# A change to a kernel

A Trainium2 kernel in raw Bass. Each change is traced through the code before it is run; then its result is given, and at the end why.

## The inputs

From the reference program:

~~~python
D_MODEL = 1024
BATCH = 1
SEQ = 1024
DEPTH = 1
DEC_BATCH = 8
DEC_SEQ = 8
PAST_LEN = 2048
PAGE_SIZE = 128
HEAD_DIM = 64
A_WIDTH = D_MODEL // 2
N_HEADS_A = A_WIDTH // HEAD_DIM
IDX_HEADS = 4
IDX_DIM = 64
IDX_SCALE = (IDX_HEADS * IDX_DIM) ** -0.5
ATT_SCALE = HEAD_DIM ** -0.5
TOPK_MAX = 256
Q_BLOCK = 128
REL_BUCKETS = 32
REL_MAX_DIST = 128
HEAD_B = 64
B_WIDTH = D_MODEL // 2
N_HEADS_B = B_WIDTH // HEAD_B
D_DECAY = 64
D_AAA = 64
D_GATE = 128
GN_EPS = 64e-5
D_FF = 4 * D_MODEL
RMS_EPS = 1e-6
RWKV_SPLIT = (B_WIDTH, D_DECAY, B_WIDTH, B_WIDTH, D_AAA, D_GATE)
RWKV_COLS = 3 * B_WIDTH + D_DECAY + D_AAA + D_GATE
RWKV_OFF = 3 * A_WIDTH + IDX_HEADS * IDX_DIM + IDX_DIM + IDX_HEADS
SPLIT_SIZES = (A_WIDTH, A_WIDTH, A_WIDTH, IDX_HEADS * IDX_DIM, IDX_DIM, IDX_HEADS, RWKV_COLS, D_MODEL, D_MODEL)
N_COLS = RWKV_OFF + RWKV_COLS + 2 * D_MODEL
kernel_name = 'hybrid_dsa_rwkv7_gated_step'
~~~

The reference program's inputs, by name, type and shape:

~~~text
x_prompt: float32 [1, 1024, 1024]
x_sample: float32 [8, 8, 1024]
cache_k: float32 [160, 128, 8, 64]
cache_v: float32 [160, 128, 8, 64]
cache_idx_k: float32 [160, 128, 64]
state_wkv: float32 [8, 8, 64, 64]
state_shift: float32 [8, 1024]
page_table: int32 [8, 16]
rel_bias: float32 [32, 8]
norm_mix: float32 [1024]
w_in: float32 [1024, 5700]
rwkv_mu: float32 [1792]
rwkv_w0: float32 [512]
rwkv_w2: float32 [64, 512]
rwkv_a0: float32 [512]
rwkv_a2: float32 [64, 512]
rwkv_g2: float32 [128, 512]
rwkv_k_k: float32 [512]
rwkv_k_a: float32 [512]
rwkv_r_k: float32 [8, 64]
rwkv_ln_w: float32 [512]
rwkv_ln_b: float32 [512]
w_branch_a: float32 [512, 1024]
w_branch_b: float32 [512, 1024]
w_out: float32 [1024, 1024]
norm_mlp: float32 [1024]
w_mlp_in: float32 [1024, 4096]
w_mlp_out: float32 [4096, 1024]
norm_final: float32 [1024]
~~~

## The kernel

This version passes the check below. Parts that the changes do not touch are left out, as marked.

~~~python
import itertools
from contextlib import ExitStack
import concourse.bass as bass
import numpy as np
from concourse import mybir
F32 = mybir.dt.float32
BF16 = mybir.dt.bfloat16
I32 = mybir.dt.int32
ALU = mybir.AluOpType
ACT = mybir.ActivationFunctionType
AX = mybir.AxisListType
ds = bass.ds
D = 1024
KO = D // 128
# ... lines 15 to 17 left out
NT = TP + TS
# ... lines 19 to 22 left out
HP = HA // 2
IH = 4
TOPK = 256
FF = 4 * D
# ... lines 27 to 32 left out
CH = [(0, 384), (384, 384), (768, 320)]
CHX = [(0, 384), (384, 384), (768, 328)]
class Prog:
    def __init__(self, nc, stack):
        self.nc, self.stack = nc, stack
        self.used = set()
# ... lines 39 to 43 left out
    def sb(self, name, shape, dt=F32, stack=None):
        return (stack or self.stack).enter_context(self.nc.sbuf_tensor(self._name(name), shape, dt))
    def ps(self, name, shape, stack):
        return stack.enter_context(self.nc.psum_tensor(self._name(name), shape, F32))
    def sem(self, name):
        self.sems.append(self.counts.enter_context(self.nc.semaphore(self._name(name))))
        return self.sems[-1]
    def stage(self, program, *args, **kw):
        self.sems = []
        with ExitStack() as self.counts:
            program(self.nc, self, *args, **kw)
            with self.nc.Block() as block:
                @block.sync
                def _(sp):
                    for s in self.sems:
                        sp.sem_clear(s)
    def dram(self, name, shape, dt=F32):
        return self.nc.dram_tensor(name, shape, dt, kind="Internal").ap()
class Chain:
    def __init__(self, eng, sem):
        self.eng, self.sem, self.n, self.seen = eng, sem, 0, 0
    def mark(self, ins):
        self.n += 1
        ins.then_inc(self.sem, 1)
# ... lines 68 to 71 left out
    def done(self, ins):
        self.mark(ins)
        self.wait()
# ... lines 75 to 80 left out
    p.ones = p.sb("ones", [128, 128])
# ... lines 82 to 101 left out
    own = ExitStack()
    xn = p.sb("x_rows", [128, 2, D], stack=own)
    ps = p.ps("xT_ps", [128, 2, 2, 512], own)
    x_in = [p.sem(f"x_in{b}") for b in range(2)]
    turned, kept = p.sem("x_turned"), p.sem("xT_kept")
    moved = [p.sem("x_moved_by_act"), p.sem("x_moved_by_dve")]
    xt_d = p.xt_d.rearrange("k p t -> p k t")
# ... lines 109 to 113 left out
            def load(n, b):
                sp.dma_start(xn[:, b, :], xp[ds(n * 128, 128), :]).then_inc(x_in[b], 16)
# ... lines 116 to 147 left out
        def evacuate(eng, copy, half):
            def one(n, b, rows):
                eng.wait_ge(turned, n + 1)
                src = ps[:, b, half, :].rearrange("p (k t) -> p k t", k=4)[:, :, 0:rows]
                copy(p.hT[:, half * 4:half * 4 + 4, ds(n * 128, rows)], src).then_inc(moved[half], 1)
            with eng.Fori(0, 4) as i:
                for b in range(2):
                    one(i * 2 + b, b, 128)
            one(8, 0, TS + NB)
        @block.scalar
        def _(act):
            evacuate(act, nc.scalar.copy, 0)
        @block.vector
        def _(dve):
            evacuate(dve, nc.vector.tensor_copy, 1)
def norm_t(nc, p, x, gain, out=None):
    own = ExitStack()
    out = x if out is None else out
    sq = p.sb("squares", [128, 4, 384], stack=own)
    rs = p.sb("rstd", [128, 3, 384], stack=own)
    ps = p.ps("sumsq_ps", [128, 3, 512], own)
    g = p.sb("gain", [128, KO], stack=own)
    eps = p.sb("eps", [128, 1], stack=own)
    g_in, squared, summed, rooted, chain = (p.sem(n) for n in ("gain_in", "squared", "summed", "rooted", "norm_chain"))
    with own, nc.Block() as block:
        @block.sync
        def _(sp):
            with nc.allow_non_contiguous_dma(reason="one gain per channel"):
                sp.dma_start(g[:, :], gain.rearrange("(k p) -> p k", p=128)).then_inc(g_in, 16)
        @block.gpsimd
        def _(pool):
            nc.gpsimd.memset(eps[:, :], 1e-6).then_inc(g_in, 1)
# ... lines 180 to 194 left out
        def _(pe):
            n = 0
            for c, (t0, w) in enumerate(CH):
                for k in range(KO):
                    pe.wait_ge(squared, n + 1)
                    nc.tensor.matmul(ps[:, c, 0:w], p.ones[:, :], sq[:, n % 4, 0:w], start=(k == 0),
                                     stop=(k == KO - 1)).then_inc(summed, 1)
                    n += 1
# ... lines 203 to 215 left out
    SLOTS = 4
    def __init__(self, nc, p, own, tag, chunks):
        self.nc, self.p, self.chunks = nc, p, chunks
        self.w = p.sb(f"w_{tag}", [128, self.SLOTS, KO * 128], stack=own)
        self.ps = p.ps(f"ps_{tag}", [128, 2, 3, 512], own)
        self.w_in = [p.sem(f"w_in_{tag}{s}") for s in range(self.SLOTS)]
        self.made = p.sem(f"made_{tag}")
        self.taken = [p.sem(f"taken_{tag}{s}") for s in range(2)]
    @staticmethod
    def nth(n, of=1, more=0):
        if isinstance(n, int):
            return n // of + more
        i, per, c = n
        return i * (per // of) + (c // of + more)
# ... lines 230 to 238 left out
        for c0, src in parts:
# ... lines 240 to 242 left out
    def multiply(self, pe, n, rhs, width=128, slices=KO, extra=0, last_slice=None):
# ... lines 244 to 249 left out
        for c, (t0, m) in enumerate(self.chunks):
# ... lines 251 to 256 left out
    def evacuate(self, eng, n, one):
        eng.wait_ge(self.made, self.nth(n, 1, 1))
        s = self.place(n) % 2
        for c, (t0, m) in enumerate(self.chunks):
            ins = one(c, self.ps[:, s, c, 0:m], slice(t0, t0 + m))
            if c == len(self.chunks) - 1:
                ins.then_inc(self.taken[s], 1)
class Keeper:
    def __init__(self, nc, p, own, tag, dense):
        self.nc, self.p, self.d = nc, p, dense
        self.stage = p.sb(f"stage_{tag}", [128, 2, NTX], stack=own)
        self.copied = p.sem(f"copied_{tag}")
        self.stored = [p.sem(f"stored_{tag}{b}") for b in range(2)]
    def keep(self, act, n, block, rows=128):
# ... lines 271 to 274 left out
        for c, (t0, m) in enumerate(d.chunks):
# ... lines 276 to 282 left out
    own = ExitStack()
# ... lines 284 to 287 left out
        def _(sp):
            for n in range(2):
                d.load(sp, n, (0, w_in[:, W_QI + n * 128:W_QI + n * 128 + 128]))
            d.load(sp, 2, (0, w_in[:, W_KI:W_KI + 68]))
        @block.tensor
        def _(pe):
            for n in range(3):
                d.multiply(pe, n, p.hT, 128 if n < 2 else 68)
        @block.scalar
        def _(act):
            for n in range(3):
                keeper.keep(act, n, B_QI + n, 128 if n < 2 else 68)
            act.wait_ge(keeper.stored[0], 32)
            act.wait_ge(keeper.stored[1], 16)
# ... lines 302 to 327 left out
    own = ExitStack()
# ... lines 329 to 335 left out
    dotted, relued, added, turned, rows_made, chain, stored = (
        p.sem(n) for n in ("dotted", "relued", "added", "kw_turned_s", "kw_rows", "score_chain", "idxk_stored"))
# ... lines 338 to 341 left out
        def _(sp):
            sp.dma_start(qi[:, :, :], p.proj[B_QI:B_QI + 2, :, 0:NT].rearrange("b p t -> p b t")).then_inc(ins_q, 16)
            for e in range(2):
                sp.dma_start(ki[64 * e:64 * e + 64, :], p.proj[B_KI, 0:64, 0:NT]).then_inc(ins_k, 16)
            sp.dma_start(kw[:, :], p.proj[B_KI, 0:68, 0:NT]).then_inc(ins_w, 16)
            sp.wait_ge(rows_made, 3)
            sp.dma_start(idxk_prompt.rearrange("b (i q) d -> q (b i) d", q=128), kn[:, 0:NI, 0:64]).then_inc(stored, 16)
            sp.dma_start(idxk_sample.rearrange("b t d -> (b t) d"), kn[0:TS, NI, 0:64]).then_inc(stored, 16)
            sp.wait_ge(stored, 32)
# ... lines 351 to 375 left out
        def _(act):
            for u, (i, h) in enumerate(units):
                act.wait_ge(dotted, u + 1)
                if u >= 4:
                    act.wait_ge(added, u - 3)
                m, n = (128, (i + 1) * 128) if i < NI else (TS, TS)
                nc.scalar.activation(rel[0:m, u % 4, 0:n], dots[0:m, u % 3, 0:n], ACT.Relu).then_inc(relued, 1)
# ... lines 383 to 415 left out
    own = ExitStack()
    pt = p.sb("page_ids", [1, NB * NPG], I32, stack=own)
    pages = p.sb("idx_pages", [128, 2, NPG * 64], stack=own)
    kt = p.sb("idx_keys_T", [128, 2, TP], stack=own)
# ... lines 420 to 427 left out
    page_in = [[p.sem(f"idx_page_in{b}_{by}") for by in ("sp", "act")] for b in range(2)]
    turned, kt_made, staged, dotted, weighed, summed, backed, kept, chain = (p.sem(n) for n in (
        "pages_turned", "kt_made", "qw_staged", "past_dotted", "past_weighed", "past_summed", "scores_backed",
        "scores_kept", "past_chain"))
    def load(eng, odd, b, s):
        for g in range(odd, NPG, 2):
            page = eng.value_load(pt[0:1, ds(b * NPG + g, 1)], min_val=0, max_val=cache_idx_k.shape[0] - 1)
            eng.dma_start(pages[:, s, g * 64:g * 64 + 64], cache_idx_k[ds(page, 1), :, :].rearrange("a p d -> (a p) d"))\
                .then_inc(page_in[s][odd], 16)
# ... lines 437 to 546 left out
    own = ExitStack()
# ... lines 548 to 563 left out
    bias = p.ps("bias_ps", [128, 2, 512], own)
    nb_in, nb_wide, nb_made, nb_sub, nb_kept = (p.sem("nb_" + n) for n in ("in", "wide", "made", "sub", "kept"))
    h_kept = p.sem("h_kept")
    chain, s_mask, m_kept = (p.sem(n) for n in ("select_chain", "sample_masked", "mask_kept"))
# ... lines 568 to 713 left out
def rwkv(nc, p, a, wkv_prompt, wkv_sample, const_d):
    own = ExitStack()
    w_in = a["w_in"]
    def sb(name, shape, dt=F32):
        return p.sb(name, shape, dt, stack=own)
    _, at = rwkv_constants()
# ... lines 720 to 722 left out
    low = sb("lora_in", [128, NTX])
    gd = sb("gate_in", [128, NTX])
    mul = sb("mu_lora", [128, 2])
# ... lines 726 to 735 left out
    mm = sb("chunk_middle", [128, NC])
# ... lines 737 to 739 left out
    kt, bt = dif[1], dif[0]
# ... lines 741 to 745 left out
    rows = sb("k_b_v_rows", [128, 4, 3, 128])
# ... lines 747 to 767 left out
    PB, XB, LO, HI = (4, 6), (5, 7), 2, 5
# ... lines 769 to 782 left out
    S = {n: p.sem("rw_" + n) for n in (*ROUND, "once_in", "lora_act", "lora_dve", "pool", "dve", "h_in", "gate_made",
                                       "gate_kept")}
    gate_w = [p.sem(f"rw_gate_w{b}") for b in range(2)]
    gate_out = [p.sem(f"rw_gate_out{b}") for b in range(2)]
    HS = [slice(64 * h, 64 * h + 64) for h in range(2)]
    Q = [slice(32 * q, 32 * q + 32) for q in range(4)]
# ... lines 789 to 795 left out
    with own, nc.Block() as block:
# ... lines 797 to 1174 left out
        def _(act):
# ... lines 1176 to 1271 left out
            for i in range(HP):
# ... lines 1273 to 1313 left out
                for c_, (t0, w) in enumerate(CH):
                    act.wait_ge(S["gn_var"], i * 3 + (3 if c_ == 0 else c_ + 1))
                    nc.scalar.activation(nrm[:, t0:t0 + w], B[:, LO + c_, 0:w], ACT.Sqrt, bias=eps_gn[:, 0:1],
                                         scale=1.0 / 64).then_inc(S["gn_root"], 1)
# ... lines 1318 to 1322 left out
        def _(dve):
# ... lines 1324 to 1389 left out
            def keep_x(i, L, l):
# ... lines 1391 to 1398 left out
                elif l < LV - 1:
                    to = xx[:, L, :, :, :].rearrange("p a n c -> p (a n) c")
# ... lines 1401 to 1550 left out
BUCKETS, MAX_DIST = 32, 128
NE, NW = 383, 384
SCALE = DH ** -0.5
def bucket_one_hot():
# ... lines 1555 to 1558 left out
    one = (np.arange(BUCKETS)[:, None] == b[None, :]).astype(np.float32)
    return np.ascontiguousarray(one[:, ::-1])
def weave(*streams):
    ahead = [[next(s), n, s] for n, s in enumerate(streams)]
    while ahead:
        first = min(ahead)
# ... lines 1565 to 1571 left out
def attention(nc, p, k_prompt, v_prompt, k_sample, v_sample, cache_k, cache_v, page_table):
    own = ExitStack()
    def sb(name, shape, dt=F32):
        return p.sb(name, shape, dt, stack=own)
# ... lines 1576 to 1599 left out
    T = p.ps("turn_ps", [128, 512], own)
# ... lines 1601 to 1604 left out
    OS, BK = M[:, 0:128], M[:, 128:256]
# ... lines 1606 to 1616 left out
    S = {n: p.sem("at_" + n) for n in names}
    k_in = [p.sem(f"at_k_in{j}") for j in range(2)]
    v_in = [p.sem(f"at_v_in{j}") for j in range(NQ)]
    HS = [slice(64 * h, 64 * h + 64) for h in range(2)]
# ... lines 1621 to 1628 left out
    with own, nc.Block() as block:
# ... lines 1630 to 1707 left out
        def _(pe):
# ... lines 1709 to 1713 left out
            def logits(G, n):
# ... lines 1715 to 1719 left out
                Q = i * NCH + P_BEFORE[t] + n
# ... lines 1721 to 1822 left out
            def sample_values(b, q_):
# ... lines 1824 to 1831 left out
                for g in range(q_ * QP, min(q_ * QP + QP, NPG + 1)):
                    for c in range(HP):
                        right = vp[:, g, c * 128:c * 128 + 128] if g < NPG else vn[:, c * 128:c * 128 + 128]
# ... lines 1835 to 1873 left out
        def _(act):
# ... lines 1875 to 1882 left out
            def keep_turned(i, key):
                n = i * NTURN + number[key]
                act.wait_ge(S["turned"], n + 1)
                if key[0] in "vk":
                    a = min(4, NI + 1 - 4 * key[1])
                    w = 128 if key[1] < 2 else TS
                    rows = vr if key[0] == "v" else kr
# ... lines 1890 to 1892 left out
                    dst, src = rows[0:w, 4 * key[1]:4 * key[1] + a, :], T[0:w, 0:a * 128]
                    src = src.rearrange("p (a c) -> p a c", a=a)
                else:
# ... lines 1896 to 1901 left out
                    dst, src = pt[:, m % 8, 0:w], T[:, 0:w]
# ... lines 1903 to 1932 left out
            def keep_keys():
                for J in range(NB * NQ):
                    b, j = divmod(J, NQ)
                    for c in (1, 3):
# ... lines 1937 to 1940 left out
                        nc.scalar.copy(ktb[:, J % 2, c, :], KT[:, 1, :]).then_inc(S["kt_act"], 1)
            def probs():
# ... lines 1943 to 1945 left out
                nc.scalar.copy(vn[0:TS, :], X[0:TS, :]).then_inc(S["vn_made"], 1)
# ... lines 1947 to 1960 left out
        def _(dve):
# ... lines 1962 to 1971 left out
            def keep_chunk(G, n, h):
# ... lines 1973 to 1975 left out
                Q = i * NCH + P_BEFORE[t] + n
# ... lines 1977 to 1996 left out
                last = mx[:, h, 0:1]
                if len(cut) == 3:
                    ch.done(V.tensor_scalar(mx[:, h, 3:4], mx[:, h, 1:2], mx[:, h, 2:3], None, ALU.max))
                    last = mx[:, h, 3:4]
                elif len(cut) == 2:
                    last = mx[:, h, 1:2]
                V.tensor_scalar(ng[:, s:s + 1], mx[:, h, 0:1], last, -1.0, ALU.max, ALU.mult).then_inc(S["kept"], 1)
# ... lines 2004 to 2008 left out
            def out(G):
                i, t = divmod(G, NI)
                dve.wait_ge(S["out_made"], G + 1)
                ch.done(V.tensor_copy(rb[:, :], O[:, 128:256]))
                V.tensor_tensor(p.att_t[:, i, t * 128:t * 128 + 128], O[:, 0:128], rb[:, :], ALU.mult)\
                    .then_inc(S["out_kept"], 1)
# ... lines 2015 to 2035 left out
            def keep_keys():
                for J in range(NB * NQ):
                    b, j = divmod(J, NQ)
                    for c in (0, 2):
                        yield b + 0.2 * j + 0.05 * c + 0.001
                        dve.wait_ge(S["k_turned"], J * HP + c + 1)
# ... lines 2042 to 2044 left out
            def mask(b, j):
# ... lines 2046 to 2048 left out
                if j == 0:
                    dve.wait_ge(S["mk_in"], (b + 1) * 16 * HP)
# ... lines 2051 to 2057 left out
                V.tensor_tensor_reduce(out=ls[:, s, j * W:j * W + W], in0=X[:, :], in1=mk[:, j * W:j * W + W],
                                       scale=1.0, scalar=NEG, op0=ALU.add, op1=ALU.max, accum_out=mxs[:, s, j:j + 1])\
# ... lines 2060 to 2079 left out
            def attend():
                for b in range(NB):
# ... lines 2082 to 2098 left out
                    V.tensor_scalar(ar[:, :], OS, ris[:, s:s + 1], None, ALU.mult).then_inc(S["rows"], 1)
                    yield b + 1.46
                    dve.wait_ge(S["back"], b + 1)
                    for h in range(2):
                        src = BK[HS[h], :].rearrange("p (c r) -> p c r", c=HP)[:, :, h * ST:h * ST + ST]
                        V.tensor_copy(p.att_t[HS[h], :, TP + b * ST:TP + b * ST + ST], src).then_inc(S["done"], 1)
            weave(prompt(), keep_keys(), sample(), attend())
            dve.wait_ge(S["done"], 2 * NB)
            dve.wait_ge(S["out_kept"], NI * HP)
def shift_rows(nc, p, shift_prompt, shift_sample):
    own = ExitStack()
    rows = p.sb("last_rows", [1 + NB, D], stack=own)
    ps = p.ps("last_rows_ps", [1 + NB, 2, 512], own)
    turned, kept, out = (p.sem("sh_" + n) for n in ("turned", "kept", "out"))
    with own, nc.Block() as block:
        @block.tensor
        def _(pe):
            for k in range(KO):
                ins = nc.tensor.transpose(ps[:, k // 4, (k % 4) * 128:(k % 4) * 128 + 128],
                                          p.hT[:, k, TP - 1:NT:ST], p.ident[:, :])
            ins.then_inc(turned, 1)
        @block.vector
        def _(dve):
            dve.wait_ge(turned, 1)
            nc.vector.tensor_copy(rows[:, :], ps[:, :, :].rearrange("p a c -> p (a c)")).then_inc(kept, 1)
        @block.sync
        def _(sp):
            sp.wait_ge(kept, 1)
# ... lines 2127 to 2244 stand in the diff
    gain_rows = p.sb("gain_of_columns", [128, D], stack=own)
    sq = p.sb("squares", [128, 2, D], stack=own)
    ss, rt, rv = (p.sb(n, [128, NI + 1], stack=own) for n in ("sum_of_squares", "root", "root_inverse"))
    eps = p.sb("eps", [128, 1], stack=own)
    ps = p.ps("y_ps", [128, 4, D], own)
    gain_in, eps_set, turned, squared, rooted, chain, kept = (
        p.sem("yo_" + n) for n in ("gain_in", "eps_set", "turned", "squared", "rooted", "chain", "kept"))
    out = [p.sem(f"yo_out{n}") for n in range(4)]
    yp = y_prompt.rearrange("b t d -> (b t) d")
    ys = y_sample.rearrange("b t d -> (b t) d")
    N = NI + 1
    W = [128] * NI + [TS]
    with own, nc.Block() as block:
        @block.gpsimd
        def _(pool):
            nc.gpsimd.memset(eps[:, :], 1e-6).then_inc(eps_set, 1)
        @block.tensor
        def _(pe):
            for n in range(N):
                if n >= 4:
                    pe.wait_ge(kept, n - 3)
                for k in range(KO):
                    ins = nc.tensor.transpose(ps[0:W[n], n % 4, k * 128:k * 128 + 128],
                                              x[:, k, n * 128:n * 128 + W[n]], p.ident[:, :])
                ins.then_inc(turned, 1)
        @block.scalar
        def _(act):
            def square(n):
                act.wait_ge(turned, n + 1)
                nc.scalar.activation(sq[0:W[n], n % 2, :], ps[0:W[n], n % 4, :], ACT.Square,
                                     accum_out=ss[0:W[n], n:n + 1]).then_inc(squared, 1)
            square(0)
            act.wait_ge(eps_set, 1)
            for n in range(N):
                if n + 1 < N:
                    square(n + 1)
                act.wait_ge(squared, n + 1)
                nc.scalar.activation(rt[0:W[n], n:n + 1], ss[0:W[n], n:n + 1], ACT.Sqrt, bias=eps[0:W[n], 0:1],
                                     scale=1.0 / D).then_inc(rooted, 1)
        @block.vector
        def _(dve):
            ch = Chain(dve, chain)
            dve.wait_ge(gain_in, 16)
            for n in range(N):
                dve.wait_ge(rooted, n + 1)
# ... lines 2290 to 2296 left out
        def _(sp):
            sp.dma_start(gain_rows[:, :], bass.AP(gain.tensor, 0, [[0, 128], [1, D]])).then_inc(gain_in, 16)
            for n in range(N):
                sp.wait_ge(kept, n + 1)
                dst = yp[n * 128:n * 128 + 128, :] if n < NI else ys
                sp.dma_start(dst, rows[0:W[n], n % 4, :]).then_inc(out[n % 4], 16)
            for s in range(4):
                sp.wait_ge(out[s], 16 * len(range(s, N, 4)))
def hybrid_step(nc, a, o, const_d, one_hot):
    stack = ExitStack()
    p = Prog(nc, stack)
    p.proj = p.dram("proj_T", (NBLK, 128, NTX))
    p.xt_d = p.dram("x_T", (KO, 128, NT))
    p.h_d = p.dram("h_T", (KO, 128, NT))
    p.bias_d = p.dram("bias_by_distance_d", (HA, 128, NW))
    p.rw_d = p.dram("rwkv_out_T", (HP, 128, NT))
    p.gate_d = p.dram("gates_T", (2 * KO, 128, NT))
    p.msk_d = p.dram("mask_of_sample", (NB, 2 * ST, NKS), BF16)
    with stack:
        p.stage(constants)
        p.mask = p.sb("mask", [128, M_OFF[-1]], BF16)
        with ExitStack() as first:
# ... lines 2319 to 2324 left out
            p.stage(causal_masks, first)
            p.stage(load_x, a["x_prompt"], a["x_sample"], a["state_shift"])
            p.stage(norm_t, p.hT, a["norm_mix"])
            p.stage(shift_rows, o["shift_prompt"], o["shift_sample"])
            p.stage(project_index, a["w_in"])
            p.stage(score_new, o["idxk_prompt"], o["idxk_sample"])
            p.stage(score_past, a["cache_idx_k"], a["page_table"])
            p.stage(project_and_select, a["w_in"], a["rel_bias"], one_hot)
        p.stage(rwkv, a, o["wkv_prompt"], o["wkv_sample"], const_d)
        p.att_t = p.sb("att_T", [128, HP, NT])
        with ExitStack() as seen:
            p.near = p.sb("near", [128, HA, 256], stack=seen)
            p.near_k = p.sb("near_of_sample", [128, 128 + ST], stack=seen)
# ... lines 2338 to 2348 stand in the diff
        "rwkv_k_a", "rwkv_r_k", "rwkv_ln_w", "rwkv_ln_b", "w_branch_a", "w_branch_b", "w_out", "norm_mlp",
        "w_mlp_in", "w_mlp_out", "norm_final"]
_OUTS = {"y_prompt": (1, TP, D), "y_sample": (NB, ST, D), "k_prompt": (1, TP, HA, DH), "v_prompt": (1, TP, HA, DH),
         "idxk_prompt": (1, TP, 64), "wkv_prompt": (1, 8, 64, 64), "shift_prompt": (1, D),
         "k_sample": (NB, ST, HA, DH), "v_sample": (NB, ST, HA, DH), "idxk_sample": (NB, ST, 64),
         "wkv_sample": (NB, 8, 64, 64), "shift_sample": (NB, D)}
def kernel(**inputs):
    import numpy as _np
    import concourse.bacc as _bacc
    from concourse import mybir as _mybir
    from concourse.bass_utils import run_bass_kernel_spmd as _run
    nc = _bacc.Bacc("TRN2", target_bir_lowering=False, num_devices=1)
    arrays, args = {}, {}
    for name in _INS:
        arr = _np.ascontiguousarray(inputs[name])
        arrays[f"in_{name}"] = arr
        args[name] = nc.dram_tensor(f"in_{name}", arr.shape, _mybir.dt.from_np(arr.dtype), kind="ExternalInput").ap()
# ... lines 2366 to 2373 left out
~~~

## The check

Each version is built for the chip and then run in the instruction-level simulator with its race detector on. The run must end, and the outputs must be finite and agree with the reference within bounds. A version can fail by a data race, a semaphore race, a deadlock, NaN or inf, wrong values, a read of memory that it has not written, or a refusal by the build. The simulator fills memory that was never written with NaN and refuses most reads of bytes that still belong to an earlier tile.

## Change 1, to the kernel above

~~~diff
--- before.py
+++ after.py
@@ -2127,118 +2127,346 @@
             sp.dma_start(shift_prompt, rows[0:1, :]).then_inc(out, 16)
             sp.dma_start(shift_sample, rows[1:1 + NB, :]).then_inc(out, 16)
             sp.wait_ge(out, 32)
-def merge_and_out(nc, p, x1, w_a, w_b, w_out):
+class Halves:
+    SLOTS, SUMS = 3, 2
+    STEPS = ("P1", "P2", "P5", "P6", "P3", "P7", "P4")
+    BANK = {"P1": 0, "P2": 1, "P5": 2, "P6": 0, "P3": 2, "P7": 0, "P4": 0}
+    OPENS = ("P1", "P2", "P5")
+    BY_ACT = ("P1", "P5", "P6", "P4")
+    BEFORE = {"P2": "P1", "P3": "P6", "P7": "P5"}
+    def __init__(self, nc, p, own, tag, kinds, kts):
+        self.nc, self.p, self.kinds, self.kts = nc, p, kinds, kts
+        self.w = p.sb(f"w_{tag}", [128, self.SLOTS, KO, 256], stack=own)
+        self.s = p.sb(f"w_sums_{tag}", [128, self.SUMS, 3, KO // 2, 128], stack=own)
+        self.ps = p.ps(f"ps_{tag}", [128, 2, 3, 512], own)
+        self.w_in = [p.sem(f"w_in_{tag}{s}") for s in range(self.SLOTS)]
+        self.made, self.by_act, self.by_dve = (p.sem(f"{n}_{tag}") for n in ("made", "kept_act", "kept_dve"))
+        self.summed = p.sem("summed_" + tag)
+        self.chain = p.sem("chain_" + tag)
+    def nth_made(self, u, step, c):
+        return 14 * u + 2 * self.STEPS.index(step) + c + 1
+    def nth_kept(self, u, step, c):
+        act = sum(8 for kind in self.kinds[:u] if kind == "keep")
+        dve = sum(6 if kind == "keep" else 14 for kind in self.kinds[:u])
+        keep = self.kinds[u] == "keep"
+        on_act = keep and step in self.BY_ACT
+        order = self.BY_ACT if on_act else [s for s in self.STEPS if not keep or s not in self.BY_ACT]
+        n = 2 * order.index(step) + c + 1
+        return (self.by_act, act + n) if on_act else (self.by_dve, dve + n)
+    def load(self, eng, u, src, m1, m2):
+        s = u % self.SLOTS
+        if u >= self.SLOTS:
+            eng.wait_ge(self.made, 14 * (u - self.SLOTS + 1))
+        k = src.shape[0] // 128
+        for n, m in enumerate((m1, m2)):
+            eng.dma_start(self.w[:, s, 0:k, 128 * n:128 * n + 128],
+                          src[:, m:m + 128].rearrange("(k p) c -> p k c", p=128)).then_inc(self.w_in[s], 16)
+    def sides(self, u):
+        s, kt = u % self.SLOTS, self.kts[u]
+        return (self.w[:, s, 0:kt, 0:128], self.w[:, s, kt:2 * kt, 0:128], self.w[:, s, 0:kt, 128:256],
+                self.w[:, s, kt:2 * kt, 128:256], *(self.s[:, u % self.SUMS, n, 0:kt, :] for n in range(3)))
+    def sum_weights(self, dve, ch, u):
+        V = self.nc.vector
+        a11, a12, a21, a22, s1, s2, s4 = self.sides(u)
+        dve.wait_ge(self.w_in[u % self.SLOTS], 32 * (u // self.SLOTS + 1))
+        ch.done(V.tensor_tensor(s1, a21, a22, ALU.add))
+        ch.mark(V.tensor_tensor(s2, s1, a11, ALU.subtract))
+        ch.done(V.tensor_tensor(a21, a11, a21, ALU.subtract))
+        V.tensor_tensor(s4, a12, s2, ALU.subtract).then_inc(self.summed, 1)
+    def multiply(self, pe, u, right, before=None):
+        a11, a12, s3, a22, s1, s2, s4 = self.sides(u)
+        left = {"P1": a11, "P2": a12, "P3": s4, "P4": a22, "P5": s1, "P6": s2, "P7": s3}
+        free = {"P1": (u - 1, "P4"), "P2": (u - 1, "P2"), "P5": (u - 1, "P3"), "P6": (u, "P1"), "P3": (u, "P5"),
+                "P7": (u, "P6"), "P4": (u, "P7")}
+        kt = self.kts[u]
+        pe.wait_ge(self.w_in[u % self.SLOTS], 32 * (u // self.SLOTS + 1))
+        for step in self.STEPS:
+            if step == "P5":
+                pe.wait_ge(self.summed, u + 1)
+            for c in range(2):
+                n, last = free[step]
+                if n >= 0:
+                    pe.wait_ge(*self.nth_kept(n, last, c))
+                for k in range(kt):
+                    if before and c == 0:
+                        before(step, k)
+                    ins = self.nc.tensor.matmul(self.ps[:, c, self.BANK[step], 0:272], left[step][:, k, :],
+                                                right[step][:, k, 272 * c:272 * c + 272],
+                                                start=(k == 0 and step in self.OPENS), stop=(k == kt - 1),
+                                                skip_group_check=True)
+                ins.then_inc(self.made, 1)
+    def out(self, eng, u, step, c):
+        eng.wait_ge(self.made, self.nth_made(u, step, c))
+        return self.ps[:, c, self.BANK[step], 0:272]
+    @staticmethod
+    def target(step, rows, c):
+        a = 272 * c
+        top, low = rows
+        return {"P1": top[:, a:a + 272], "P2": top[:, a:a + 272], "P6": top[:, 544 + a:816 + a],
+                "P3": top[:, 544 + a:816 + a], "P5": low[:, 544 + a:816 + a], "P7": low[:, 544 + a:816 + a],
+                "P4": low[:, a:a + 272]}[step]
+    def keep_by_act(self, act, u, rows, steps=BY_ACT):
+        for step in steps:
+            for c in range(2):
+                self.nc.scalar.copy(self.target(step, rows, c), self.out(act, u, step, c)).then_inc(self.by_act, 1)
+    def add_by_dve(self, dve, u, step, rows):
+        for c in range(2):
+            ps = self.out(dve, u, step, c)
+            if step in self.BEFORE:
+                dve.wait_ge(*self.nth_kept(u, self.BEFORE[step], c))
+            to = self.target(step, rows, c)
+            self.nc.vector.tensor_tensor(to, to, ps, ALU.add).then_inc(self.by_dve, 1)
+def right_sides(b, t1, t2, t4, kt):
+    b11, b21 = b[:, 0:kt, 0:544], b[:, kt:2 * kt, 0:544]
+    t3, b22 = b[:, 0:kt, 544:1088], b[:, kt:2 * kt, 544:1088]
+    return {"P1": b11, "P2": b21, "P3": b22, "P4": t4, "P5": t1, "P6": t2, "P7": t3}
+def merge_and_mlp(nc, p, x1, w_a, w_b, w_out, gain, w_1, w_2):
     own = ExitStack()
-    merged = p.sb("merged", [128, KO, NT], stack=own)
-    gate = p.sb("gates", [128, 4, NT], stack=own)
-    yb = p.sb("gated_b", [128, NT], stack=own)
-    rw_t = p.sb("rwkv_T", [128, HP, NT], stack=own)
-    d = Dense(nc, p, own, "mo", CH)
-    rw_in, x_in, merged_b = (p.sem("mo_" + n) for n in ("rw_in", "x_in", "b"))
-    gate_in = [p.sem(f"mo_gate_in{b}") for b in range(4)]
-    N = 2 * KO
+    H2, R, LO, HI = KO // 2, FF // D, slice(0, 544), slice(544, 1088)
+    A, BR, OUT, ML = 0, H2, 2 * H2, 3 * H2
+    N = ML + R * KO
+    d = Halves(nc, p, own, "mm", ["keep"] * (2 * H2) + ["add"] * H2 + (["keep"] * H2 + ["add"] * H2) * R,
+               [HP // 2] * (2 * H2) + [H2] * (H2 + R * KO))
+    merged = hid = p.sb("merged_then_hidden", [128, KO, NT], stack=own)
+    tm = p.sb("sums_of_right_sides", [128, 3, H2, 544], stack=own)
+    hm = p.sb("rwkv_T_and_gates_then_h_mlp", [128, KO, NT], stack=own)
+    rw_t, gate = hm[:, 0:HP, :], hm[:, HP:KO, :]
+    yb = p.sb("gated_b", [128, 2, NT], stack=own)
+    rs = p.sb("squares_then_rstd", [128, NT], stack=own)
+    g = p.sb("gain", [128, KO], stack=own)
+    eps = p.sb("eps", [128, 1], stack=own)
+    sq = p.ps("squares_ps", [128, 2, 512], own)
+    t1_x, t2_x = p.att_t[:, :, LO], p.att_t[:, :, HI]
+    t4_x = yb.rearrange("p a (b t) -> p (a b) t", b=2)
+    att_sums, rw_sums = tm[:, :, 0:HP // 2, :], x1[:, KO - 3:KO, :].rearrange("p a (b t) -> p a b t", b=2)
+    a_right = right_sides(p.att_t, att_sums[:, 0, :, :], att_sums[:, 1, :, :], att_sums[:, 2, :, :], HP // 2)
+    b_right = right_sides(rw_t, rw_sums[:, 0, :, :], rw_sums[:, 1, :, :], rw_sums[:, 2, :, :], HP // 2)
+    m_right = h_right = right_sides(merged, tm[:, 0, :, :], tm[:, 1, :, :], tm[:, 2, :, :], H2)
+    x_right = right_sides(hm, t1_x, t2_x, t4_x, H2)
+    rw_in, x_in, g_in, eps_set, a_sums, b_sums, a_gated, m_ready, hm_made, x_sums, squared, sq_added, summed, rooted, \
+        rstd, h_ready = (p.sem("mm_" + n) for n in (
+            "rw_in", "x_in", "g_in", "eps_set", "a_sums", "b_sums", "a_gated", "m_ready", "hm_made", "x_sums", "squared",
+            "sq_added", "summed", "rooted", "rstd", "h_ready"))
+    gate_in = [p.sem(f"mm_gate_in{n}") for n in range(2)]
     with own, nc.Block() as block:
         @block.sync
         def _(sp):
-            for n in range(3 * KO):
-                c = slice((n % KO) * 128, (n % KO) * 128 + 128)
-                d.load(sp, n, (0, (w_a, w_b, w_out)[n // KO][:, c]))
+            for u in range(2 * H2):
+                j = u % H2
+                d.load(sp, u, w_a if u < H2 else w_b, j * 128, (j + H2) * 128)
+                if u >= 2:
+                    if u - 2 < H2:
+                        sp.wait_ge(a_gated, u - 1)
+                    else:
+                        sp.wait_ge(m_ready, 2 * (u - 2 - H2) + 2)
+                for n in range(2):
+                    sp.dma_start(gate[:, 2 * (u % 2) + n, :], p.gate_d[KO * (u // H2) + j + H2 * n])\
+                        .then_inc(gate_in[u % 2], 16)
+                if u == 0:
+                    sp.dma_start(rw_t, p.rw_d.rearrange("c p t -> p c t")).then_inc(rw_in, 16)
+                if u == 2:
+                    sp.dma_start(x1[:, 0:KO - 3, :], p.xt_d[0:KO - 3].rearrange("k p t -> p k t")).then_inc(x_in, 16)
+                    with nc.allow_non_contiguous_dma(reason="one gain per channel"):
+                        sp.dma_start(g[:, :], gain.rearrange("(k p) -> p k", p=128)).then_inc(g_in, 16)
+            for j in range(H2):
+                d.load(sp, OUT + j, w_out, j * 128, (j + H2) * 128)
+                if j == 2:
+                    sp.wait_ge(d.made, 14 * OUT)
+                    sp.dma_start(x1[:, KO - 3:KO, :], p.xt_d[KO - 3:KO].rearrange("k p t -> p k t")).then_inc(x_in, 16)
+            for r in range(R):
+                for j in range(H2):
+                    d.load(sp, ML + r * KO + j, w_1, r * D + j * 128, r * D + (j + H2) * 128)
+                for j in range(H2):
+                    d.load(sp, ML + r * KO + H2 + j, w_2[r * D:r * D + D, :], j * 128, (j + H2) * 128)
+        @block.gpsimd
+        def _(pool):
+            nc.gpsimd.memset(eps[:, :], 1e-6).then_inc(eps_set, 1)
+            nc.gpsimd.memset(rs[:, :], 0.0).then_inc(eps_set, 1)
+        @block.tensor
+        def _(pe):
+            def wants(sem, n, step_, k_):
+                def before(step, k):
+                    if step == step_ and k == k_:
+                        pe.wait_ge(sem, n)
+                return before
+            def merged_ready(step, k):
+                if step in ("P1", "P2") and k == H2 - 1:
+                    pe.wait_ge(m_ready, 2 * H2 - (step == "P1"))
+            def norm_sums():
+                pe.wait_ge(sq_added, 4 * KO)
+                for c in range(4):
+                    if c >= 2:
+                        pe.wait_ge(rooted, c - 1)
+                    nc.tensor.matmul(sq[:, c % 2, 0:272], p.ones[:, :], rs[:, 272 * c:272 * c + 272], start=True,
+                                     stop=True).then_inc(summed, 1)
+            def x_ready(step, k):
+                if step in ("P1", "P2") and k == H2 - 1:
+                    pe.wait_ge(hm_made, 2 * H2 - (step == "P1"))
+                if step == "P5" and k == 0:
+                    pe.wait_ge(x_sums, H2)
+                if step == "P6" and k == 0:
+                    norm_sums()
+            for j in range(H2):
+                d.multiply(pe, A + j, a_right, wants(a_sums, 4, "P5", 0) if j == 0 else None)
+            pe.wait_ge(rw_in, 16)
+            for j in range(H2):
+                d.multiply(pe, BR + j, b_right, wants(b_sums, 4, "P5", 0) if j == 0 else None)
+            for j in range(H2):
+                d.multiply(pe, OUT + j, m_right, merged_ready if j == 0 else None)
+            for r in range(R):
+                def hidden_ready(step, k):
+                    if step in ("P1", "P2") and k == H2 - 1:
+                        pe.wait_ge(h_ready, 2 * H2 * (r + 1) - (step == "P1"))
+                for j in range(H2):
+                    d.multiply(pe, ML + r * KO + j, x_right, x_ready if r == 0 and j == 0 else None)
+                for j in range(H2):
+                    d.multiply(pe, ML + r * KO + H2 + j, h_right, hidden_ready if j == 0 else None)
         @block.scalar
         def _(act):
-            for n in range(N):
-                if n >= 4:
-                    act.wait_ge(d.taken[n % 2], (n - 4) // 2 + 1)
-                act.dma_start(gate[:, n % 4, :], p.gate_d[n]).then_inc(gate_in[n % 4], 16)
-                if n == 1:
-                    act.dma_start(rw_t[:, :, :], p.rw_d.rearrange("c p t -> p c t")).then_inc(rw_in, 16)
-            act.dma_start(x1[:, :, :], p.xt_d.rearrange("k p t -> p k t")).then_inc(x_in, 16)
-        @block.tensor
-        def _(pe):
-            for n in range(KO):
-                d.multiply(pe, n, p.att_t, slices=HP)
-            pe.wait_ge(rw_in, 16)
-            for n in range(KO, N):
-                d.multiply(pe, n, rw_t, slices=HP)
-            pe.wait_ge(merged_b, 3 * KO)
-            for n in range(N, N + KO):
-                d.multiply(pe, n, merged)
+            for j in range(H2):
+                d.keep_by_act(act, A + j, (merged[:, j, :], merged[:, j + H2, :]))
+            for j in range(H2):
+                if j:
+                    act.wait_ge(m_ready, 2 * j)
+                d.keep_by_act(act, BR + j, (yb[:, 0, :], yb[:, 1, :]))
+            act.wait_ge(g_in, 16)
+            def scaled(n):
+                nc.scalar.mul(hm[:, n, :], x1[:, n, :], g[:, n:n + 1]).then_inc(hm_made, 1)
+            n_sq = 0
+            for j in range(H2):
+                act.wait_ge(*d.nth_kept(OUT + j, "P3", 1))
+                scaled(j)
+                act.wait_ge(*d.nth_kept(OUT + j, "P4", 1))
+                scaled(j + H2)
+                for n in (j, j + H2):
+                    for c in range(4):
+                        if n_sq >= 2:
+                            act.wait_ge(sq_added, n_sq - 1)
+                        nc.scalar.activation(sq[:, c % 2, 0:272], x1[:, n, 272 * c:272 * c + 272], ACT.Square)\
+                            .then_inc(squared, 1)
+                        n_sq += 1
+            def roots():
+                act.wait_ge(eps_set, 1)
+                for c in range(4):
+                    act.wait_ge(summed, c + 1)
+                    nc.scalar.activation(rs[:, 272 * c:272 * c + 272], sq[:, c % 2, 0:272], ACT.Sqrt, bias=eps[:, 0:1],
+                                         scale=1.0 / D).then_inc(rooted, 1)
+            for r in range(R):
+                for j in range(H2):
+                    rows = (hid[:, j, :], hid[:, j + H2, :])
+                    d.keep_by_act(act, ML + r * KO + j, rows, ("P1", "P5"))
+                    if r == 0 and j == 0:
+                        roots()
+                    d.keep_by_act(act, ML + r * KO + j, rows, ("P6", "P4"))
         @block.vector
         def _(dve):
             V = nc.vector
-            for n in range(N):
-                col, g = merged[:, n % KO, :], gate[:, n % 4, :]
-                dve.wait_ge(gate_in[n % 4], 16 * (n // 4) + 16)
-                if n < KO:
-                    d.evacuate(dve, n, lambda c, ps, t: V.tensor_tensor(col[:, t], ps, g[:, t], ALU.mult))
-                else:
-                    if n > KO:
-                        dve.wait_ge(merged_b, 3 * (n - KO))
-                    d.evacuate(dve, n, lambda c, ps, t: V.tensor_tensor(yb[:, t], ps, g[:, t], ALU.mult))
-                    dve.wait_ge(d.taken[n % 2], n // 2 + 1)
-                    for c, (t0, m) in enumerate(CH):
-                        V.tensor_tensor(col[:, t0:t0 + m], col[:, t0:t0 + m], yb[:, t0:t0 + m], ALU.add)\
-                            .then_inc(merged_b, 1)
+            ch = Chain(dve, d.chain)
+            def half_sums(b, sums, kt, sem):
+                b11, b12, b21, b22 = b[:, 0:kt, LO], b[:, 0:kt, HI], b[:, kt:2 * kt, LO], b[:, kt:2 * kt, HI]
+                t1, t2, t4 = (sums[:, n, :, :] for n in range(3))
+                V.tensor_tensor(t1, b12, b11, ALU.subtract).then_inc(sem, 1)
+                dve.wait_ge(sem, 1)
+                V.tensor_tensor(t2, b22, t1, ALU.subtract).then_inc(sem, 1)
+                V.tensor_tensor(b12, b22, b12, ALU.subtract).then_inc(sem, 1)
+                dve.wait_ge(sem, 2)
+                V.tensor_tensor(t4, b21, t2, ALU.subtract).then_inc(sem, 1)
+            def upper_sums(top, low, t1, t2):
+                ch.done(V.tensor_tensor(t1, top[:, HI], top[:, LO], ALU.subtract))
+                ch.mark(V.tensor_tensor(t2, low[:, HI], t1, ALU.subtract))
+                ch.done(V.tensor_tensor(top[:, HI], low[:, HI], top[:, HI], ALU.subtract))
+            d.sum_weights(dve, ch, 0)
+            half_sums(p.att_t, att_sums, HP // 2, a_sums)
+            for j in range(H2):
+                u, rows = A + j, (merged[:, j, :], merged[:, j + H2, :])
+                d.add_by_dve(dve, u, "P2", rows)
+                d.sum_weights(dve, ch, u + 1)
+                if j == 1:
+                    dve.wait_ge(rw_in, 16)
+                    half_sums(rw_t, rw_sums, HP // 2, b_sums)
+                for step in ("P3", "P7"):
+                    d.add_by_dve(dve, u, step, rows)
+                dve.wait_ge(gate_in[u % 2], 32 * (u // 2) + 32)
+                dve.wait_ge(*d.nth_kept(u, "P7", 1))
+                dve.wait_ge(*d.nth_kept(u, "P4", 1))
+                ch.mark(V.tensor_tensor(rows[0], rows[0], gate[:, 2 * (u % 2), :], ALU.mult))
+                V.tensor_tensor(rows[1], rows[1], gate[:, 2 * (u % 2) + 1, :], ALU.mult).then_inc(a_gated, 1)
+            dve.wait_ge(a_gated, H2)
+            for j in range(H2):
+                u, rows = BR + j, (yb[:, 0, :], yb[:, 1, :])
+                top, low, (gt, gl) = merged[:, j, :], merged[:, j + H2, :], (gate[:, 2 * (u % 2) + n, :] for n in range(2))
+                d.add_by_dve(dve, u, "P2", rows)
+                d.sum_weights(dve, ch, u + 1)
+                for step in ("P3", "P7"):
+                    d.add_by_dve(dve, u, step, rows)
+                dve.wait_ge(gate_in[u % 2], 32 * (u // 2) + 32)
+                dve.wait_ge(*d.nth_kept(u, "P7", 1))
+                ch.mark(V.tensor_tensor(rows[0], rows[0], gt, ALU.mult))
+                ch.done(V.tensor_tensor(rows[1][:, HI], rows[1][:, HI], gl[:, HI], ALU.mult))
+                V.tensor_tensor(top, top, rows[0], ALU.add).then_inc(m_ready, 1)
+                ch.mark(V.tensor_tensor(low[:, HI], low[:, HI], rows[1][:, HI], ALU.add))
+                dve.wait_ge(*d.nth_kept(u, "P4", 1))
+                ch.done(V.tensor_tensor(rows[1][:, LO], rows[1][:, LO], gl[:, LO], ALU.mult))
+                ch.mark(V.tensor_tensor(low[:, LO], low[:, LO], rows[1][:, LO], ALU.add))
+                dve.wait_ge(m_ready, 2 * j + 1)
+                upper_sums(top, low, tm[:, 0, j, :], tm[:, 1, j, :])
+                V.tensor_tensor(tm[:, 2, j, :], low[:, LO], tm[:, 1, j, :], ALU.subtract).then_inc(m_ready, 1)
             dve.wait_ge(x_in, 16)
-            for n in range(N, N + KO):
-                col = x1[:, n - N, :]
-                d.evacuate(dve, n, lambda c, ps, t: V.tensor_tensor(col[:, t], col[:, t], ps, ALU.add))
-            for s in range(2):
-                dve.wait_ge(d.taken[s], N // 2 + KO // 2)
-def mlp(nc, p, x1, hm, w_1, w_2):
-    own = ExitStack()
-    hid = p.sb("hidden", [128, KO, NT], stack=own)
-    d = Dense(nc, p, own, "ml", CH)
-    squared = p.sem("ml_squared")
-    R, PER = FF // D, 2 * KO
-    with own, nc.Block() as block:
-        @block.sync
-        def _(sp):
-            def load(i, n):
-                first = isinstance(i, int)
-                for j in range(KO):
-                    d.load(sp, n(j), (0, w_1[:, j * 128:j * 128 + 128] if first else w_1[:, ds(i * D + j * 128, 128)]))
-                for j in range(KO):
-                    c = slice(j * 128, j * 128 + 128)
-                    d.load(sp, n(KO + j), (0, w_2[0:D, c] if first else w_2[ds(i * D, D), c]))
-            load(0, lambda j: j)
-            with sp.Fori(1, R) as i:
-                load(i, lambda j: (i, PER, j))
-        @block.tensor
-        def _(pe):
-            def blocks(i, n):
-                for j in range(KO):
-                    d.multiply(pe, n(j), hm)
-                for j in range(KO):
-                    if j == 0:
-                        pe.wait_ge(squared, i * KO + (KO - 1))
-                    d.multiply(pe, n(KO + j), hid,
-                               last_slice=(lambda: pe.wait_ge(squared, i * KO + KO)) if j == 0 else None)
-            blocks(0, lambda j: j)
-            with pe.Fori(1, R) as i:
-                blocks(i, lambda j: (i, PER, j))
-        @block.scalar
-        def _(act):
-            def hidden(i, n):
-                for j in range(KO):
-                    d.evacuate(act, n(j), lambda c, ps, t: nc.scalar.activation(hid[:, j, t], ps, ACT.Relu))
-                    act.wait_ge(d.taken[j % 2], d.nth(n(j), 2, 1))
-                    nc.scalar.activation(hid[:, j, :], hid[:, j, :], ACT.Square).then_inc(squared, 1)
-            hidden(0, lambda j: j)
-            with act.Fori(1, R) as i:
-                hidden(i, lambda j: (i, PER, j))
-        @block.vector
-        def _(dve):
-            def add(n):
-                for j in range(KO):
-                    d.evacuate(dve, n(KO + j), lambda c, ps, t: nc.vector.tensor_tensor(x1[:, j, t], x1[:, j, t], ps,
-                                                                                       ALU.add))
-            add(lambda j: j)
-            with dve.Fori(1, R) as i:
-                dve.wait_ge(d.taken[0], i * KO)
-                dve.wait_ge(d.taken[1], i * KO)
-                add(lambda j: (i, PER, j))
-            for s in range(2):
-                dve.wait_ge(d.taken[s], R * KO)
+            dve.wait_ge(eps_set, 2)
+            for j in range(H2):
+                u, top, low = OUT + j, hm[:, j, :], hm[:, j + H2, :]
+                if j == 1:
+                    dve.wait_ge(x_in, 32)
+                for step in d.STEPS:
+                    d.add_by_dve(dve, u, step, (x1[:, j, :], x1[:, j + H2, :]))
+                    if step == "P5":
+                        d.sum_weights(dve, ch, u + 1)
+                dve.wait_ge(hm_made, 2 * j + 2)
+                upper_sums(top, low, t1_x[:, j, :], t2_x[:, j, :])
+                V.tensor_tensor(t4_x[:, j, :], low[:, LO], t2_x[:, j, :], ALU.subtract).then_inc(x_sums, 1)
+                for n in range(8):
+                    q = 8 * j + n
+                    dve.wait_ge(squared, q + 1)
+                    if q >= 4:
+                        dve.wait_ge(sq_added, q - 3)
+                    a = 272 * (n % 4)
+                    V.tensor_tensor(rs[:, a:a + 272], rs[:, a:a + 272], sq[:, n % 2, 0:272], ALU.add)\
+                        .then_inc(sq_added, 1)
+            def scaled_square(a, t):
+                ch.done(V.scalar_tensor_tensor(out=a, in0=a, scalar=0.0, in1=rs[:, t], op0=ALU.max, op1=ALU.mult))
+                return V.tensor_tensor(a, a, a, ALU.mult)
+            for r in range(R):
+                for j in range(H2):
+                    u = ML + r * KO + j
+                    top, low = rows = (hid[:, j, :], hid[:, j + H2, :])
+                    d.add_by_dve(dve, u, "P2", rows)
+                    d.sum_weights(dve, ch, u + 1)
+                    if r == 0 and j == 0:
+                        for c in range(4):
+                            dve.wait_ge(rooted, c + 1)
+                            a = rs[:, 272 * c:272 * c + 272]
+                            V.reciprocal(a, a).then_inc(rstd, 1)
+                    d.add_by_dve(dve, u, "P3", rows)
+                    dve.wait_ge(*d.nth_kept(u, "P3", 1))
+                    if r == 0 and j == 0:
+                        dve.wait_ge(rstd, 4)
+                    scaled_square(top, slice(0, NT)).then_inc(h_ready, 1)
+                    d.add_by_dve(dve, u, "P7", rows)
+                    dve.wait_ge(*d.nth_kept(u, "P7", 1))
+                    ch.mark(scaled_square(low[:, HI], HI))
+                    dve.wait_ge(h_ready, 2 * (r * H2 + j) + 1)
+                    upper_sums(top, low, tm[:, 0, j, :], tm[:, 1, j, :])
+                    dve.wait_ge(*d.nth_kept(u, "P4", 1))
+                    ch.done(scaled_square(low[:, LO], LO))
+                    V.tensor_tensor(tm[:, 2, j, :], low[:, LO], tm[:, 1, j, :], ALU.subtract).then_inc(h_ready, 1)
+                for j in range(H2):
+                    u = ML + r * KO + H2 + j
+                    dve.wait_ge(*d.nth_kept(u - KO if r else OUT + j, "P4", 1))
+                    for step in d.STEPS:
+                        d.add_by_dve(dve, u, step, (x1[:, j, :], x1[:, j + H2, :]))
+                        if step == "P5" and u + 1 < N:
+                            d.sum_weights(dve, ch, u + 1)
+            dve.wait_ge(*d.nth_kept(N - 1, "P4", 1))
 def norm_rows_out(nc, p, x, gain, y_prompt, y_sample):
     own = ExitStack()
     rows = p.sb("y_rows", [128, 4, D], stack=own)
@@ -2338,11 +2566,8 @@
             p.stage(attention, o["k_prompt"], o["v_prompt"], o["k_sample"], o["v_sample"], a["cache_k"], a["cache_v"],
                     a["page_table"])
         x1 = p.sb("x1", [128, KO, NT])
-        p.stage(merge_and_out, x1, a["w_branch_a"], a["w_branch_b"], a["w_out"])
-        with ExitStack() as last:
-            hm = p.sb("h_mlp", [128, KO, NT], stack=last)
-            p.stage(norm_t, x1, a["norm_mlp"], hm)
-            p.stage(mlp, x1, hm, a["w_mlp_in"], a["w_mlp_out"])
+        p.stage(merge_and_mlp, x1, a["w_branch_a"], a["w_branch_b"], a["w_out"], a["norm_mlp"], a["w_mlp_in"],
+                a["w_mlp_out"])
         p.stage(norm_rows_out, x1, a["norm_final"], o["y_prompt"], o["y_sample"])
 _INS = ["x_prompt", "x_sample", "cache_k", "cache_v", "cache_idx_k", "state_wkv", "state_shift", "page_table",
         "rel_bias", "norm_mix", "w_in", "rwkv_mu", "rwkv_w0", "rwkv_w2", "rwkv_a0", "rwkv_a2", "rwkv_g2", "rwkv_k_k",
~~~

### Trace

1. Hunks in order.
- `merge_and_out` and `mlp` go. `Halves` arrives: weights `w` (3 slots), sums `s` (2 slots), PSUM `ps` of 6 banks, semaphores `w_in`, `made`, `by_act`, `by_dve`, `summed`, `chain`.
- `right_sides` names seven right operands.
- `merge_and_mlp`: `merged`/`hid` share bytes; `hm` holds rwkv rows and gates, then MLP input; `yb`, `tm`, `rs` and the last three rows of `x1` hold sums; `sq` takes 2 banks. New semaphores include `x_in`, `m_ready`, `h_ready`.
- `hybrid_step` calls one stage in place of three, dropping `h_mlp` and that `norm_t` call.

2. Algebra. S1=a21+a22, S2=S1-a11, S3=a11-a21, S4=a12-S2; T1=b12-b11, T2=b22-T1, T3=b22-b12, and T4 is taken as b21-T2. Bank 0 holds P1, then P1+P6, then +P7, then +P4; bank 2 holds P5, then P5+P3. Top left P1+P2, top right (P1+P6)+(P5+P3), lower right P5+(P1+P6+P7), lower left the final bank 0. These are the four Winograd blocks, the sign of P4 being absorbed by T4.

3. Can a bank be overwritten early, or its bits cleared? Only P1, P2, P5 carry `start`, each alone in its bank, and the Trainium skill's PSUM page says `first_mm` clears one bank's bits. P6 waits for P1 kept, P7 for P6, P4 for P7, the next P1 for `(u - 1, "P4")`; bank 2 likewise through P5/P3. Each c has its own bank. `BANK` gives 6 banks plus `sq` 2, which is 8.

4. Counts. A "keep" unit gives 8 on `by_act` and 6 on `by_dve`; an "add" unit 14 on `by_dve`. `made` gains 14 per unit. These match `nth_kept` and `nth_made`.

5. Weights. Load u=3 waits `made` 14; u=10 waits 112. `sum_weights(u+1)` follows the P2 add of u, so unit u-1's readers of that sum slot are finished. It overwrites a21, which PE reads only as S3 in P7, after `pe.wait_ge(self.summed, u + 1)` at P5. In-place order inside DVE: S1 is done before a21 is replaced. Closed.

6. Gates. u=2 waits `a_gated` 1, u=5 waits 4, u=6 waits `m_ready` 2, u=7 waits 4. Each pair of DMAs on `gate_in[u % 2]` is issued after the previous pair's reader waited for 32 more, so these shared increments are ordered. No cycle: load u precedes the gate wait at u.

7. Does OUT 0 read `merged` rows 0..2 too soon, since `merged_ready` waits only at k=3? P1 waits for BR 3's P4 kept by ACT, and ACT entered BR 3 after `m_ready` 6, which covers rows 0..2. Row 3 needs 7 for P1 and 8 for P2; both are waited. For ML 0 the same path runs through OUT 3's P4 and DVE's `hm_made` 6 at j=2. For the hidden rows, P4 of ML+3 waits for P7 kept, which follows the top square of row 3. Closed.

8. Reused bytes. `tm` as attention sums is read until unit 3; DVE rewrites it after BR `made`, and PE finishes matmuls in order. `yb` as `t4_x` is written in OUT, after the BR reads. `hm` is rewritten by ACT after OUT adds, hence after rwkv and gate readers. In `yb`, BR j waits `m_ready` 2j.

9. Norm. 32 squares run through two `sq` banks: square 2 waits `sq_added` 1, and the add at q=4 waits `sq_added` 1. `norm_sums` waits 32. PE c=2 waits `rooted` 1, while ACT reaches `roots()` after P1 and P5, which PE has already issued. No deadlock. `relu(a) * rs`, squared, equals the former relu square on normalised rows.

10. Space. 24576+12288+34816+26112+34816+8704+4352+36 gives 145700 bytes; `x1` 34816 and `att_t` 17408 bring 197924. `mask` and the remaining constants depend on omitted lines (`M_OFF`), so the total cannot be formed.

11. `x_in`. SP issues, at u=2, `x1[:, 0:KO - 3, :]` with 16 on `x_in`; at OUT j=2, after `sp.wait_ge(d.made, 14 * OUT)`, it issues `x1[:, KO - 3:KO, :]` with another 16 on the same semaphore. DVE waits `dve.wait_ge(x_in, 16)` before OUT 0 and 32 at j=1. OUT 0 uses rows 0 and 4, both from the first DMA.

12. Is the second DMA held until the first is complete, or until DVE passed its wait for 16? `made` 112 means the BR matmuls finished. Those depend on weights, `rw_in`, sums, and kept counts. None of the engines behind that count has waited on `x_in`: its first wait comes after DVE's whole BR loop, and BR 3's last DVE work (the gating after P7) is not needed for `made` 112. Thus DMA 2 can be in flight while DVE waits for 16.

13. Does queue order help? Both come from SP. The Trainium skill's DMA page states that completion is not FIFO per issuing engine, and that with two DMAs in flight on one semaphore the later one's increments can fill the count. So 16 may be met by a mixture while rows 0 and 4 are not all landed, if DMA 1 is still in flight when DMA 2 is issued. The bytes themselves are disjoint from DMA 2, so a fault would be in the count, not an overlap of writes. In time DMA 1 has many units of matmul to finish, so values would come out right; as far as traced here, the order is still missing.

14. Other shared DMA semaphores: `w_in[s]` waits for the full pair and its reload is gated by `made`; `rw_in` and `g_in` have one DMA each. `eps_set` is two memsets of one engine in one order, and DVE waits for 2. None repeats the pattern.

15. Weighing. Arithmetic, banks and slot reuse close. The one open item is the wait for 16 on `x_in`, perhaps reachable by increments of two unordered DMAs; whether the detector credits SP's queue order is uncertain. Space is tight but undecidable from the printed lines. The forecast is a semaphore race at `dve.wait_ge(x_in, 16)`.

Verdict before the run: it fails with a semaphore race (chance of passing: 36 in 100).

### Result

The version passed the check. It also gave the right result on a Trainium2 chip.

## Why change 1 passed

A near version failed with a data race:

~~~text
RaceCondition: Single-core race (core 0)
WRITE(sums_of_right_sides) without proper synchronization with prior op READ(sums_of_right_sides) which is PE instruction #9546, but this WRITE is only synchronized with PE instructions through #9537.
Prior Instruction I-20797 :  PE Matmult wait:S[kept_dve_mm]>=39 out=[dt.float32@ps_mm_set+1024:[[3072, 128], [1, 272]]] in=[dt.float32@sums_of_right_sides_set+1088:[[6528, 128], [1, 272]], dt.float32@w_sums_mm_set+1536:[[3072, 128], [1, 128]]] start_tensor_calc=True stop_tensor_calc=False tile_size=(128, 128) tile_position=(0, 0) 
[cut]
~~~

From that version to this one (the hunks that bear on the fault; 2 others are left out):

~~~diff
--- before.py
+++ after.py
@@ -2239,5 +2239,5 @@
     t1_x, t2_x = p.att_t[:, :, LO], p.att_t[:, :, HI]
     t4_x = yb.rearrange("p a (b t) -> p (a b) t", b=2)
-    att_sums, rw_sums = tm[:, :, 0:HP // 2, :], tm[:, :, HP // 2:HP, :]
+    att_sums, rw_sums = tm[:, :, 0:HP // 2, :], x1[:, KO - 3:KO, :].rearrange("p a (b t) -> p a b t", b=2)
     a_right = right_sides(p.att_t, att_sums[:, 0, :, :], att_sums[:, 1, :, :], att_sums[:, 2, :, :], HP // 2)
     b_right = right_sides(rw_t, rw_sums[:, 0, :, :], rw_sums[:, 1, :, :], rw_sums[:, 2, :, :], HP // 2)
@@ -2266,9 +2266,12 @@
                     sp.dma_start(rw_t, p.rw_d.rearrange("c p t -> p c t")).then_inc(rw_in, 16)
                 if u == 2:
-                    sp.dma_start(x1[:, :, :], p.xt_d.rearrange("k p t -> p k t")).then_inc(x_in, 16)
+                    sp.dma_start(x1[:, 0:KO - 3, :], p.xt_d[0:KO - 3].rearrange("k p t -> p k t")).then_inc(x_in, 16)
                     with nc.allow_non_contiguous_dma(reason="one gain per channel"):
                         sp.dma_start(g[:, :], gain.rearrange("(k p) -> p k", p=128)).then_inc(g_in, 16)
             for j in range(H2):
                 d.load(sp, OUT + j, w_out, j * 128, (j + H2) * 128)
+                if j == 2:
+                    sp.wait_ge(d.made, 14 * OUT)
+                    sp.dma_start(x1[:, KO - 3:KO, :], p.xt_d[KO - 3:KO].rearrange("k p t -> p k t")).then_inc(x_in, 16)
             for r in range(R):
                 for j in range(H2):
@@ -2408,4 +2416,6 @@
             for j in range(H2):
                 u, top, low = OUT + j, hm[:, j, :], hm[:, j + H2, :]
+                if j == 1:
+                    dve.wait_ge(x_in, 32)
                 for step in d.STEPS:
                     d.add_by_dve(dve, u, step, (x1[:, j, :], x1[:, j + H2, :]))
~~~

The tightest spot is where the b-branch sums live while PE still multiplies by them. Here `rw_sums` is `x1[:, KO - 3:KO, :]`, rows 5 to 7, and the DMA that refills those rows follows `sp.wait_ge(d.made, 14 * OUT)`. That is 112, so all eight branch units are done. `dve.wait_ge(x_in, 32)` at j = 1 precedes the first use of row 5.

The near version kept these sums in `tm[:, :, HP // 2:HP, :]`. The prior matmul reads `sums_of_right_sides` at +1088, which is 2 × 544 or `tm[:, 0, 2, :]`, with `kept_dve_mm` >= 39. That count is 6 × 6 + 3, the P3 of unit 6, so the matmul is the first P5 of unit 7 (BR 3). The unnamed write is likely `upper_sums` at BR j = 2, which had waited only for unit 6's P4. With kt = 2, unit 7's P1 and P2 take eight matmuls, so P5 is the ninth, matching #9537 against #9546.

The rule comes from code and message: a rewrite by another engine, with no barrier in between, needs a wait covering the last reader. Attention sums in `tm` rows 0 and 1 are safe, since any BR P4 follows all A matmuls.

The trace in hindsight. Step 15 went wrong, and not only in its forecast: the wait it calls "reachable by increments of two unordered DMAs" was not reported, and the two DMAs are ordered. Step 13 took it that "the order is still missing", and step 15 doubted whether the detector credits SP's queue order, yet the forecast assumed that it would not. The run shows no report. A likely reason is that SP, when it issues DMA 2, is already ordered after DMA 1 through those weight loads, PE's waits and `made` 112, but no message says so. The code shows both DMAs on `sp`, disjoint rows, and a wait for 16 that comes after all branch units.

The page's statement on shared semaphores stands: completion is not FIFO per issuing engine, and one correct chip run does not refute it. What the page warns of, two DMAs in flight on one semaphore, does not arise here, since DMA 1 has landed before DMA 2 is issued.

Step 8 cleared `tm` and `yb` but did not visit `rw_sums` in `x1`; step 11 quoted its guard, and step 12 used it, only to attack `x_in`. The counts in steps 4, 6, 9 and 10 recount correctly.

To carry over. When sums that later matmuls read share a buffer with results written per unit, find the last reading unit and check that the writer waits for that unit and not only its own. Keep a hazard that a skill page states for the chip apart from what the checker is known to report.
